# A change to a kernel

A Trainium2 kernel in raw Bass. Each change is traced through the code before it is run; then its result is given, and at the end why.

## The inputs

From the reference program:

~~~python
D_MODEL = 1024
BATCH = 1
SEQ = 256
DEPTH = 1
DEC_BATCH = 1
DEC_SEQ = 64
PAST_LEN = 128
CHUNK = 64
GLA_HEADS = 4
GLA_DK = D_MODEL // 2 // GLA_HEADS
GLA_DV = D_MODEL // GLA_HEADS
GLA_RANK = 16
GLA_GATE_NORM = 16.0
GLA_NORM_EPS = 1e-5
RWKV_HEAD = 64
RWKV_DIM = D_MODEL
RWKV_HEADS = RWKV_DIM // RWKV_HEAD
RWKV_W_RANK = 64
RWKV_A_RANK = 64
RWKV_G_RANK = 128
RWKV_GN_EPS = 64e-5
SSM_INNER = 2 * D_MODEL
SSM_HEADDIM = 64
SSM_HEADS = SSM_INNER // SSM_HEADDIM
SSM_GROUPS = 4
SSM_STATE = 128
SSM_CONV = 4
SSM_CONV_DIM = SSM_INNER + 2 * SSM_GROUPS * SSM_STATE
SSM_NORM_EPS = 1e-5
N_EXPERTS = 64
TOP_K = 8
N_EXPERT_GROUPS = 8
TOPK_GROUPS = 4
D_EXPERT = D_MODEL // 4
D_SHARED = D_EXPERT
ROUTED_SCALE = 2.5
MOE_BLOCK = 256
DN_ALPHA = (2.0 * DEPTH) ** 0.25
DN_BETA = (8.0 * DEPTH) ** -0.25
LN_EPS = 1e-5
N_GATE = 3 * D_MODEL
GLA_PROJ = 2 * GLA_HEADS * GLA_DK + 2 * GLA_HEADS * GLA_DV + GLA_RANK
SSM_PROJ = SSM_INNER + SSM_CONV_DIM + SSM_HEADS
~~~

The reference program's inputs, by name, type and shape:

~~~text
x_prompt: float32 [1, 256, 1024]
x_sample: float32 [1, 64, 1024]
state_gla: float32 [1, 1, 4, 128, 256]
state_rwkv: float32 [1, 1, 16, 64, 64]
state_rwkv_shift: float32 [1, 1, 1, 3328]
state_ssm: float32 [1, 1, 32, 64, 128]
state_ssm_conv: float32 [1, 1, 3, 3072]
ln_in_g: float32 [1024]
ln_in_b: float32 [1024]
w_in: float32 [1, 1024, 14640]
gla_wa2: float32 [1, 16, 512]
gla_ba: float32 [1, 512]
gla_norm_g: float32 [1, 256]
gla_wo: float32 [1, 1024, 1024]
rwkv_mu: float32 [1, 3328]
rwkv_w0: float32 [1, 1024]
rwkv_w2: float32 [1, 64, 1024]
rwkv_a0: float32 [1, 1024]
rwkv_a2: float32 [1, 64, 1024]
rwkv_g2: float32 [1, 128, 1024]
rwkv_k_k: float32 [1, 1024]
rwkv_k_a: float32 [1, 1024]
rwkv_r_k: float32 [1, 16, 64]
rwkv_ln_g: float32 [1, 1024]
rwkv_ln_b: float32 [1, 1024]
rwkv_wo: float32 [1, 1024, 1024]
ssm_conv_w: float32 [1, 4, 3072]
ssm_conv_b: float32 [1, 3072]
ssm_dt_bias: float32 [1, 32]
ssm_a_log: float32 [1, 32]
ssm_d: float32 [1, 32]
ssm_norm_g: float32 [1, 2048]
ssm_wo: float32 [1, 2048, 1024]
w_out: float32 [1, 1024, 1024]
ln1_g: float32 [1, 1024]
ln1_b: float32 [1, 1024]
w_router: float32 [1, 1024, 64]
router_bias: float32 [1, 64]
exp_w1: float32 [1, 64, 1024, 256]
exp_w3: float32 [1, 64, 1024, 256]
exp_w2: float32 [1, 64, 256, 1024]
sh_w1: float32 [1, 1024, 256]
sh_w3: float32 [1, 1024, 256]
sh_w2: float32 [1, 256, 1024]
ln2_g: float32 [1, 1024]
ln2_b: float32 [1, 1024]
~~~

## The kernel

This version passes the check below. Parts that the changes do not touch are left out, as marked.

~~~python
import concourse.bass as bass
from concourse import mybir
from contextlib import ExitStack, contextmanager
FP32 = mybir.dt.float32
I32 = mybir.dt.int32
ALU = mybir.AluOpType
ACT = mybir.ActivationFunctionType
AX = mybir.AxisListType
D = 1024
KT = D // 128
NTOK = 320
TT3 = 3
L = 64
# ... lines 14 to 26 left out
HEAD_R, FILL = 4, 8
# ... lines 28 to 30 left out
N_S0 = N_RW + NCH * FILL
# ... lines 32 to 35 left out
V_MU, V_W0, V_A0, V_KK, V_KA, V_RK, V_LNG, V_LNB = 0, 26, 34, 42, 50, 58, 66, 74
# ... lines 37 to 51 left out
def hybrid_layer(nc, io):
    ctx = ExitStack()
    with ctx:
        sems = {}
        def sem(name):
            if name not in sems:
                sems[name] = ctx.enter_context(nc.semaphore(name))
            return sems[name]
# ... lines 60 to 64 left out
        CON = sb("constants", NC)
# ... lines 66 to 69 left out
        REGION = sb("region", 53100 - (NC + NV + NT * 6 + TT3 * D + KT * NTOK))
        ID, ONE, BLK = (CON[:, c:c + 128] for c in (C_ID, C_ONE, C_BLK))
        M2, ML, E = CON[:, C_M2:C_M2 + 128], CON[:, C_ML:C_ML + 64], CON[:, C_E:C_E + 64]
        LH, PM, SEL, TRI = (CON[:, a:a + n] for a, n in ((C_LH, 128), (C_PM, 16), (C_SEL, 32), (C_TRI, 128)))
        at = [0]
        def size(shape):
            n = 1
            for k in shape:
                n *= k
            return n
        def take(*shape):
            n = size(shape)
            v = REGION[:, at[0]:at[0] + n]
            at[0] += n
            return shaped(v, *shape)
        def shaped(v, *shape):
            names = "abcd"[:len(shape)]
            if len(shape) <= 1:
                return v
            return v.rearrange(f"p ({' '.join(names)}) -> p {' '.join(names)}",
                               **{k: s for k, s in zip(names[1:], shape[1:])})
        def vec(a, n, w):
            return VEC[:, a:a + n].unsqueeze(2).to_broadcast([128, n, w])
        def over(ap, n, m, w):
            return ap.unsqueeze(1).to_broadcast([128, n, w])
        def head(ap, h):
            return ap[64 * h:64 * h + 64]
        def half(ap, h):
            return ap[64 * h:64 * h + 64, :, 64 * h:64 * h + 64]
        def bank(b, *shape, n=512):
            return shaped(PS[:, b, 0:n], *shape)
        def banks(b, k, *shape):
            v = PS[:, b:b + k, :].rearrange("p b n -> p (b n)")
            return shaped(v, *shape)
        WR = take(RING, KT, 128)
        STG = take(RING, NCH, CW)
        OT = take(32, NTOK)
        mixer_base = at[0]
        UR, US = take(26, L + 1), take(26, L)
        LOW, GS = take(L), take(L)
        (WS, AS, CS, GP, G, GI, KK, SQ, K2, KA, TA, BQ, BV, YS) = (take(8, L) for _ in range(14))
# ... lines 111 to 117 stand in the diff
        GATE, BVL = take(8, L), take(8, L)
        assert at[0] <= REGION.shape[1], at[0]
        LORA, G2 = (OT[:, 16:].rearrange("p a b -> p (a b)")[:, k * D:k * D + D] for k in range(2))
        at[0] = mixer_base
        UX, UZ, UM = take(24, CW), take(16, L), take(L)
        XC, TMP2, XS_, XD = take(24, L), take(12, L), take(16, L), take(16, L)
        XTBD, XDBD, XEBD = take(16, 128), take(16, 128), take(16, 128)
        BT2, CT, BTM, CBM = take(4, 2, L), take(4, L), take(4, 128), take(4, L)
        T1, AB, LB, DT2, AC2, SELL = take(L), take(L), take(L), take(2, L), take(2, L), take(32)
        DTS, ACS, ALS, EL, NA = take(16), take(16), take(16), take(32), take(1)
        RD, SEG, EBC, YO, YC, SN = take(16, L), take(16, L), take(16, L), take(16, L), take(16, L), take(2048)
        RG, CVO = take(4, L), take(24, HIST)
        assert at[0] <= REGION.shape[1], at[0]
        at[0] = mixer_base
        UG, UA, WA2 = take(24, L), take(L), take(512)
        T4, AB4, LB4, CS4, EG, EI, EE, QD, KI, KE, SCT, RG4 = (take(4, L) for _ in range(12))
        VT, KET, SG, O8, SQO, RR = take(8, 128), take(4, 128), take(4, 256), take(8, L), take(8, L), take(8, L)
        mixer_end = at[0]
        at[0] = mixer_base
        GT = take(24, NCH, L)
        GTF = GT.rearrange("p t c w -> p t (c w)")
        EW = shaped(REGION[:, 0:24576], 2, 12288)
        W13 = [shaped(EW[:, p, 0:8192], 2, 4096) for p in range(2)]
        W2 = [shaped(EW[:, p, 8192:12288], 2, 2048) for p in range(2)]
        at[0] = mixer_end
        assert mixer_base + 24 * NTOK <= mixer_end and 24576 <= mixer_end
        WRT, RB, SCO, CHO, PLACE, TIE3 = take(KT, NE), take(NE), take(3, NE), take(3, NE), take(3, NE), take(3, NE)
        SBI, TIE, TIE2, TRK, GTE, CTOT = (take(NE) for _ in range(6))
        TOP, GSC, GM, CNT, FLAGW = take(NG, 8), take(8), take(8), take(1), take(1)
        INFO, OH, XE = take(3, 2 * NE), take(2, 3, 128), take(KT, 128)
        SIL, HID, HIDT, SHID, GA = take(256), take(256), take(2, 128), take(2, NTOK), take(2)
        LN1, BN1, MV1, RS1 = take(2, D), take(3, 2, 6), take(3, 2), take(3)
        late = at[0]
        MG, MTMP, WOUT = take(8, NTOK), take(2, NTOK), take(KT, D)
        assert at[0] <= REGION.shape[1], at[0]
        at[0] = late
        Y, ACC, LN2, BN2, MV2, RS2 = take(2, D), take(3, D), take(2, D), take(3, 2, 6), take(3, 2), take(3)
        assert at[0] <= REGION.shape[1], at[0]
        IDX = ctx.enter_context(nc.sbuf_tensor("row_index", [128, 2], I32))
        FLAG = ctx.enter_context(nc.sbuf_tensor("overflow", [128, 1], I32))
        ROWS = shaped(REGION[:, 0:24576], TT3, TOPK, D)
        SKIP = 4096
        def convolve(e, k, tmp):
            n = k.stop - k.start
            x = XC[:, k]
            for i in range(4):
                e.tensor_tensor(tmp if i else x, UX[:, k, i:i + L], vec(V_CW + 24 * i + k.start, n, L), ALU.mult)
# ... lines 165 to 168 left out
            e.tensor_tensor(x, x, vec(V_CB + k.start, n, L), ALU.add)
# ... lines 170 to 195 left out
        def _(sp):
# ... lines 197 to 211 left out
            for k in range(2):
                sp.dma_start(LORA[64 * k:64 * k + 64], io['small_w'][64 * k:64 * k + 64, k * D:k * D + D]
                             ).then_inc(sem("small_w_in"), 16)
            sp.dma_start(G2, io['small_w'][:, 2 * D:3 * D]).then_inc(sem("small_w_in"), 16)
# ... lines 216 to 225 left out
            def fill_weights(c, fs):
                for f in fs:
                    weights(c * (FILL // RING) + (N_RW + f) // RING, (N_RW + f) % RING)
# ... lines 229 to 233 left out
                sp.wait_ge(sem("last_rows"), 1 + s)
                sp.dma_start(io['out_shift'][s], SHO).then_inc(sem("last_rows_out"), 16)
            chunk_rows(0)
            for c in range(NPC - 1):
                chunk_rows(c + 1)
                fill_weights(c, range(FILL))
            shift_out(0)
            chunk_rows(NPC)
            fill_weights(NPC - 1, range(FILL))
# ... lines 243 to 245 left out
            fill_weights(NPC, range(RING, FILL))
# ... lines 247 to 257 left out
            sp.wait_ge(sem("rw_vtok"), NCH)
# ... lines 259 to 263 left out
            sp.wait_ge(sem("last_rows_out"), 32)
# ... lines 265 to 279 left out
                sp.wait_ge(sem("last_rows"), 3 + s)
# ... lines 281 to 297 left out
            sp.wait_ge(sem("last_rows_out"), 64)
# ... lines 299 to 382 left out
            sp.wait_ge(sem("pair_done"), NE // 2)
            with overflow(sp):
                with sp.Fori(0, NE // 2) as m:
                    sp.wait_ge(sem("pair_done"), m * (NBLK - 1) + NE // 2)
                    for i in range(2):
                        up_weights(m * 2 + i, 0, i)
                        down_weights(m * 2 + i, 0, i)
            sp.wait_ge(sem("rows_over"), 1)
            for t in range(TT3):
                w = 128 if t < 2 else 64
                sp.dma_start(ROWS[0:w, t, :, :], slots[t * 1024:t * 1024 + w * 8, :].rearrange("(p k) d -> p k d", k=8)
                             ).then_inc(sem(f"slots_in{t}"), 16)
            for t in range(TT3):
                sp.wait_ge(sem("y_ready"), t + 1)
                w = 128 if t < 2 else 64
                sp.dma_start(io['out_y'][t, 0:w], ACC[0:w, t, :]).then_inc(sem("y_out"), 16)
            sp.wait_ge(sem("y_out"), 16 * TT3)
        @block.tensor
        def _(pe):
            mm, turned = nc.tensor.matmul, nc.tensor.transpose
            def project(m, i):
                n = m * RING + i
                pe.wait_ge(sem(f"weights_in{i}"), (m + 1) * 16)
                pe.wait_ge(sem("tile_moved"), n + 1)
                for k in range(KT):
                    last = mm(PS[:, 6 + i % 2, 0:NTOK], WR[:, i, k, :], H0T[:, k, :], start=(k == 0), stop=(k == KT - 1))
                last.then_inc(sem("tile_done"), 1)
            pe.wait_ge(sem("consts_in"), 16)
            for t in range(TT3):
                w = 128 if t < 2 else 64
                pe.wait_ge(sem("h_ready"), t + 1)
                for k in range(KT):
                    last = turned(bank(2 * t + k // 4, 4, 128)[:, k % 4], H0[:, t, k * 128:k * 128 + 128], ID)
                last.then_inc(sem("h_turned"), 1)
            pe.wait_ge(sem("h0T_ready"), TT3)
            with pe.Fori(0, PRE // RING) as m:
                for i in range(RING):
# ... lines 420 to 429 stand in the diff
                    for h in range(2):
                        last = mm(head(out(j), h), head(lhs(j), h), head(rhs(j), h), **kw)
                return last
            def heads_onto(out, lhs, rhs, first, end):
                for j in range(8):
                    for h in range(2):
                        last = mm(head(out(j), h), head(lhs(j), h), head(rhs(j), h), start=first and j == 0, stop=end,
                                  skip_group_check=True)
                return last
            b = [bank(k, 8, L) for k in range(6)]
# ... lines 440 to 466 stand in the diff
                heads(lambda j: b[2][:, j], lambda j: BIN[:, j], lambda j: E, **full)
                heads(lambda j: b[3][:, j], lambda j: KIN[:, j], lambda j: E, **full).then_inc(sem("rw_bktok"), 1)
                for r in range(6):
                    pe.wait_ge(sem("rw_psk"), c * 6 + (r + 1))
                    if r == 0:
                        pe.wait_ge(sem("rw_lv"), c * 6 + 1)
                    elif r < 5:
                        pe.wait_ge(sem("rw_lva"), c * 4 + r)
                    if r < 5:
                        heads(lambda j: b[4][:, j], lambda j: PTT[:, j, 0], lambda j: PSK[:, r % 2, j],
                              **full).then_inc(sem("rw_power"), 1)
                    pe.wait_ge(sem("rw_lv"), c * 6 + (r + 1))
                    cols = slice(0, 1) if r == 0 else slice(0, 2) if r < 4 else slice(1, 2)
                    heads(lambda j: w[:, j, cols], lambda j: PSK[:, r % 2, j], lambda j: PTT[:, j, cols],
                          **full).then_inc(sem("rw_inverse"), 1)
                    if r < 3:
                        fill(2 + r)
                    if r == 4:
                        fill(5)
                    if r == 0:
                        pe.wait_ge(sem("rw_tok"), one)
                        if ahead:
                            front_lora(c + 1)
# ... lines 490 to 497 stand in the diff
                    pe.wait_ge(sem("state_in"), 16)
                heads_onto(lambda j: b[5][:, j], lambda j: SK[:, j, 0], lambda j: VS[:, j], True, False)
                heads_onto(lambda j: b[5][:, j], lambda j: AR[:, j, 0], lambda j: SS[:, j], False, True
                           ).then_inc(sem("rw_x"), 1)
                pe.wait_ge(sem("rw_tt"), one)
                heads_onto(lambda j: b[0][:, j], lambda j: SS[:, j], lambda j: AR[:, j, 1], True, False)
                heads_onto(lambda j: b[0][:, j], lambda j: VS[:, j], lambda j: SK[:, j, 1], False, False)
# ... lines 505 to 529 stand in the diff
            for n in range(N_S0, N_S0 + HEAD_S // 2):
                project(n // RING, n % RING)
            meet(pe, 2)
            def ssm(c):
                def fill(f):
                    project(c * (FILL_S // RING) + (N_SSM + f) // RING, (N_SSM + f) % RING)
                one = c + 1
                pe.wait_ge(sem("ss_ac"), one)
                pe.wait_ge(sem("ss_state"), one)
                mm(PS[:, 2, 0:32], DT2, SEL, **full)
                mm(PS[:, 2, 32:64], AC2, SEL, **full)
                mm(PS[:, 2, 64:96], ONE, SELL, **full)
                for k in range(2):
                    last = mm(bank(3 + k, 8, L), LH, RD[:, 8 * k:8 * k + 8, :], **full)
                last.then_inc(sem("ss_bc"), 1)
                fill(0)
                pe.wait_ge(sem("ss_xs"), one)
                w = banks(0, 2, 16, L)
                for j in range(16):
                    last = mm(w[:, j], XTBD[:, j], E, **full)
                last.then_inc(sem("ss_xtok"), 1)
                pe.wait_ge(sem("ss_bcs"), one + 1)
                w = bank(5, 4, L, n=256)
                for g in range(4):
                    last = mm(w[:, g], BT2[:, g], CT[:, g], **full)
                pe.wait_ge(sem("ss_seg"), one)
                w = bank(2, 4, 128)
                for g in range(4):
                    last = turned(w[:, g], BT2[:, g].rearrange("p a b -> p (a b)"), ID)
                last.then_inc(sem("ss_cb"), 1)
                fill(1)
                pe.wait_ge(sem("decays"), one)
                pe.wait_ge(sem("ss_state"), one)
                if c is NPC:
                    pe.wait_ge(sem("state_in"), 32)
                w = banks(3, 2, 16, L)
                for j in range(16):
                    last = mm(w[:, j], SN[:, j * 128:j * 128 + 128], CT[:, j // 4], **full)
                pe.wait_ge(sem("ss_mt"), one)
                w = banks(0, 2, 16, L)
                for j in range(16):
                    last = mm(w[:, j], XDBD[:, j], SEG[:, j], **full)
                last.then_inc(sem("mixed"), 1)
                fill(2)
# ... lines 574 to 576 left out
                for j in range(16):
                    last = mm(w[:, j], BTM[:, j // 4], XEBD[:, j], **full)
# ... lines 579 to 581 left out
                for k in range(4):
                    last = mm(w, ONE, YO.rearrange("p (g i) b -> p g i b", i=4)[:, :, k, :], start=(k == 0), stop=(k == 3))
                last.then_inc(sem("square_sums"), 1)
                fill(3)
# ... lines 586 to 594 left out
            def gla(c):
                def fill(f):
                    if c is not NPC:
                        project(c * (FILL_G // RING) + (N_GLA + f) // RING, (N_GLA + f) % RING)
# ... lines 599 to 601 left out
                for j in range(4):
                    last = mm(bank(0, 4, L, n=256)[:, j], WA2[:, j * 128:j * 128 + 128], UA, **full)
# ... lines 604 to 608 left out
                for f in range(3):
                    fill(f)
# ... lines 611 to 615 left out
                for h in range(4):
                    last = mm(bank(0, 4, L, n=256)[0:64, h], KI[:, h], QD[:, h], **full)
# ... lines 618 to 624 left out
                for j in range(8):
                    mm(bank(4, 8, L)[:, j], VT[:, j], SCT[:, j // 2], start=True, stop=False)
                    last = mm(bank(4, 8, L)[:, j], SG[:, j // 2, (j % 2) * 128:(j % 2) * 128 + 128], QD[:, j // 2],
# ... lines 628 to 630 left out
                for h in range(4):
                    last = mm(w[:, h], KET[:, h], VT[:, 2 * h:2 * h + 2], **full)
                last.then_inc(sem("state_sums"), 1)
                fill(3)
                pe.wait_ge(sem("squares"), NCH + one)
                for k in range(2):
                    last = mm(bank(5, 4, L, n=256), ONE, SQO.rearrange("p (g i) b -> p g i b", i=2)[:, :, k, :],
# ... lines 638 to 644 left out
            def merge_part(d, q, b):
                pe.wait_ge(sem(f"weights_in{q}"), d * 16 + 16 * ((NT + RING - 1 - q) // RING + 1))
                for k in range(KT):
                    last = mm(PS[:, b, 0:NTOK], WR[:, q, k, :], OT[:, 8 * q + k, :],
# ... lines 649 to 670 left out
            def w_out(t):
                w = 128 if t < 2 else 64
                for h in range(2):
                    for k in range(KT):
                        last = mm(PS[0:w, 2 * t + h, :], MG[:, k, t * 128:t * 128 + w], WOUT[:, k, h * 512:h * 512 + 512],
                                  start=(k == 0), stop=(k == KT - 1))
                last.then_inc(sem("w_out_done"), 1)
            def route(t):
# ... lines 679 to 684 left out
                for k in range(KT):
                    last = mm(PS[0:w, 2 * t, 0:NE], H0T[:, k, t * 128:t * 128 + w], WRT[:, k, :], start=(k == 0), stop=(k == KT - 1))
# ... lines 687 to 695 left out
            for f in (2, 3, 0, 1):
                if f == 0:
                    pe.wait_ge(sem("scores"), TT3)
                for k in range(KT):
                    last = mm(PS[:, 4 + f, 0:NTOK], w13[:, k, f * 128:f * 128 + 128], H0T[:, k, :],
# ... lines 701 to 703 left out
            for t in range(TT3):
                for u in range(t + 1):
                    last = mm(PS[:, 3, t * NE:t * NE + NE], TRI if u == t else ONE, CHO[:, u, :], start=(u == 0), stop=(u == t))
            for u in range(TT3):
                last = mm(PS[:, 3, 192:192 + NE], ONE, CHO[:, u, :], start=(u == 0), stop=(u == TT3 - 1))
# ... lines 709 to 711 left out
            for t in range(TT3):
                w = 128 if t < 2 else 64
                pe.wait_ge(sem("shared_free"), t + 1)
                for h in range(2):
                    for f in range(2):
                        last = mm(PS[0:w, 4 + 2 * (t % 2) + h, :], SHID[:, f, t * 128:t * 128 + w],
# ... lines 718 to 723 left out
            def gather(n, m, p, h):
# ... lines 725 to 727 left out
                for k in range(4):
                    for t in range(TT3):
                        last = mm(bank(h, 4, 128)[:, k], H0[:, t, (4 * h + k) * 128:(4 * h + k) * 128 + 128], OH[:, p, t, :],
# ... lines 731 to 733 left out
                else:
                    for t in range(TT3):
                        last = mm(PS[:, 4, 0:4], OH[:, p, t, :], INFO[:, t, bass.ds(m * 4, 4)], start=(t == 0), stop=(t == TT3 - 1))
                    last.then_inc(sem("x_done"), 1)
            def hidden(n, p, loads):
# ... lines 739 to 741 left out
                for k in range(KT):
                    for i in range(2):
                        last = mm(PS[tiles(i), 2, :], XE[:, k, tiles(i)], W13[p][:, i, k * 512:k * 512 + 512],
# ... lines 745 to 751 left out
            def down(n, p, loads):
# ... lines 753 to 756 left out
                for h in range(2):
                    for f in range(2):
                        for i in range(2):
                            last = mm(PS[tiles(i), 5 + h, :], HIDT[:, f, tiles(i)],
# ... lines 761 to 788 left out
        def _(act):
            def a_(out, in_, f, **kw):
                return nc.scalar.activation(out, in_, f, **kw)
            def root(x, asked, n, done):
                act.wait_ge(sem(asked), n)
                a_(x, x, ACT.Sqrt)
                act.drain().then_inc(sem(done), 1)
            for t in range(TT3):
                w = 128 if t < 2 else 64
                root(RS[:, t:t + 1], "ln_var", t + 1, "ln_rstd")
# ... lines 799 to 823 left out
                    last = a_(half(out, h), src[64 * h:64 * h + 64, :, :], func)
                return last
            b = [bank(k, 8, L) for k in range(6)]
            def front_low(c):
                act.wait_ge(sem("rw_us"), c + 1)
                a_(LOW[0:64, :], US[0:64, 24, :], ACT.Tanh)
                a_(LOW[64:128, :], US[64:128, 24, :], ACT.Copy)
                a_(GS, US[:, 25, :], ACT.Sigmoid)
                act.drain().then_inc(sem("rw_low"), 1)
            def front_decay(c):
                act.wait_ge(sem("rw_wa"), c + 1)
                a_(WS, WS, ACT.Sigmoid)
                a_(AS, AS, ACT.Sigmoid)
                act.drain().then_inc(sem("rw_sig"), 1)
            def front_exp(c):
                act.wait_ge(sem("rw_cs"), c + 1)
                a_(G, CS, ACT.Exp, scale=-DECAY)
                a_(GI, CS, ACT.Exp, scale=DECAY)
                a_(GP, GP, ACT.Exp, scale=-DECAY)
                act.drain().then_inc(sem("rw_exp"), 1)
            def rwkv(c, late, ahead):
                def fill(f):
                    move(c * (FILL // RING) + (N_RW + f) // RING, (N_RW + f) % RING)
                one, w = c + 1, banks(0, 2, 8, 2, L)
                a_(GSL, GS, ACT.Copy)
                act.wait_ge(sem("rw_vtok"), one)
                a_(VS, b[5], ACT.Copy)
                fill(0)
                fill(1)
                act.wait_ge(sem("rw_bktok"), one)
                a_(BTOK, b[2], ACT.Copy)
                a_(KTOK, b[3], ACT.Copy)
                act.drain().then_inc(sem("rw_tok"), 1)
                for r in range(4):
                    act.wait_ge(sem("rw_inverse"), c * 6 + (r + 1))
                    a_(PTT[:, :, 0, :], w[:, :, 0], ACT.Copy)
                    act.drain().then_inc(sem("rw_lva"), 1)
# ... lines 861 to 867 stand in the diff
                        root(TA, "rw_varc", c, "rw_rstd")
                    if r == 1 and ahead:
                        front_decay(c + 1)
                act.wait_ge(sem("rw_late"), one)
                act.wait_ge(sem("rw_gate"), one)
                a_(GATE, b[5], ACT.Copy)
                act.drain().then_inc(sem("rw_gated"), 1)
                if ahead:
                    front_exp(c + 1)
                fill(5)
                fill(6)
                for f in range(7, FILL):
                    fill(f)
            for n in range(PRE, N_RW):
# ... lines 882 to 888 stand in the diff
                rwkv(c, True, True)
            rwkv(NPC, True, False)
            root(TA, "rw_varc", NCH, "rw_rstd")
            for n in range(N_S0, N_S0 + HEAD_S // 2):
                move(n // RING, n % RING)
            meet(act, 2)
            a_(NA, VEC[:, V_ALOG:V_ALOG + 1], ACT.Exp)
            act.drain().then_inc(sem("gates_ready"), 1)
            nc.scalar.sem_inc(sem("ss_bcs"), 1)
            def softplus(c):
                act.wait_ge(sem("softplus_in"), c + 1)
                a_(LB, AB, ACT.Exp, scale=-1.0)
                act.drain()
                a_(LB, LB, ACT.Ln, bias=1.0)
                act.drain().then_inc(sem("softplus_out"), 1)
            def ssm(c):
                def fill(f):
                    move(c * (FILL_S // RING) + (N_SSM + f) // RING, (N_SSM + f) % RING)
                one = c + 1
                act.wait_ge(sem("ss_conv"), one)
                a_(XS_, XC[:, 0:16], ACT.Silu)
                diag(XTBD, XC[:, 0:16], ACT.Silu)
                act.drain().then_inc(sem("ss_xs"), 1)
                for k in range(2):
                    a_(BT2[:, :, k, :], XC[:, 16:20], ACT.Silu)
                a_(CT, XC[:, 20:24], ACT.Silu)
                act.drain().then_inc(sem("ss_bcs"), 1)
                fill(0)
                act.wait_ge(sem("ss_z_in"), one * 16)
                a_(UZ, UZ, ACT.Silu)
                act.drain().then_inc(sem("gate_silu"), 1)
                act.wait_ge(sem("ss_seg"), one)
                a_(EBC, banks(3, 2, 16, L), ACT.Exp)
                a_(SEG, SEG, ACT.Exp)
                a_(EL, EL, ACT.Exp)
                a_(ALS, ALS, ACT.Exp)
                act.drain().then_inc(sem("decays"), 1)
                if c is not NPC:
                    softplus(c + 1)
                fill(1)
# ... lines 929 to 931 left out
                fill(2)
# ... lines 933 to 935 left out
                root(RG, "variance", one, "rstd")
                fill(3)
# ... lines 938 to 948 left out
            def gla(c):
                def fill(f):
                    if c is not NPC:
                        move(c * (FILL_G // RING) + (N_GLA + f) // RING, (N_GLA + f) % RING)
# ... lines 953 to 963 left out
                fill(0)
# ... lines 965 to 969 left out
                fill(1)
                a_(RR, UG[:, 16:24, :], ACT.Silu)
                act.drain().then_inc(sem("gate_silu"), 1)
                fill(2)
                root(RG4, "variance", NCH + one, "rstd")
                fill(3)
# ... lines 976 to 985 left out
            def h1_root(t):
                root(RS1[:, t:t + 1], "ln_var", TT3 + t + 1, "ln_rstd")
# ... lines 988 to 1041 left out
            for t in range(TT3):
                w = 128 if t < 2 else 64
                root(RS2[0:w, t:t + 1], "ln_var", 2 * TT3 + t + 1, "ln_rstd")
        @block.vector
        def _(dve):
            def tt(out, a, b, op):
                return dve.tensor_tensor(out, a, b, op)
            def ts(out, a, s1, s2, op0, op1=None):
                return dve.tensor_scalar(out, a, s1, s2, op0, op1) if op1 is not None else \
                    dve.tensor_scalar(out, a, s1, s2, op0)
            def stt(out, a, s, b, op0, op1):
                return dve.scalar_tensor_tensor(out=out, in0=a, scalar=s, in1=b, op0=op0, op1=op1)
            mul, add, sub, mx = ALU.mult, ALU.add, ALU.subtract, ALU.max
            def layer_norm(X, t, g, b, n_ln, BN=BN, MV=MV, RS=RS, w=128, eps=1e-5):
                X, BN, MV, RS, g, b = X[0:w], BN[0:w], MV[0:w], RS[0:w], g[0:w], b[0:w]
                for k in range(2):
                    dve.bn_stats(BN[:, t, k, :], X[:, t, k * 512:k * 512 + 512])
                dve.drain()
                dve.bn_aggr(MV[:, t, :], BN[:, t, :, :].rearrange("p a b -> p (a b)"))
                dve.drain()
                ts(RS[:, t:t + 1], MV[:, t, 1:2], eps, None, add)
                dve.drain()
                dve.reciprocal(RS[:, t:t + 1], RS[:, t:t + 1])
                dve.drain().then_inc(sem("ln_var"), 1)
                dve.wait_ge(sem("ln_rstd"), n_ln)
                ts(X[:, t, :], X[:, t, :], MV[:, t, 0:1], RS[:, t:t + 1], sub, mul)
                dve.drain()
                tt(X[:, t, :], X[:, t, :], g, mul)
                dve.drain()
                tt(X[:, t, :], X[:, t, :], b, add)
                return dve.drain()
            dve.memset(STG, 0.0)
            dve.drain().then_inc(sem("stage_zero"), 1)
            dve.wait_ge(sem("ln_in"), 32)
            for t in range(TT3):
                if t < 2:
                    dve.wait_ge(sem("x_rest" if t else "x_first"), 16)
                layer_norm(H0, t, LNB[:, 0, :], LNB[:, 1, :], t + 1).then_inc(sem("h_ready"), 1)
            dve.memset(MIX, 0.0)
            dve.wait_ge(sem("consts_in"), 16)
            dve.wait_ge(sem("vectors_in"), 32)
            dve.drain().then_inc(sem("rw_ur_free"), 1)
            meet(dve, 1)
            nc.vector.sem_inc(sem("rw_state"), 1)
            dve.wait_ge(sem("consts_in"), 16)
            dve.wait_ge(sem("vectors_in"), 32)
            b = [bank(k, 8, L) for k in range(6)]
            r, k, v = US[:, 0:8, :], US[:, 8:16, :], US[:, 16:24, :]
            def front_rates(c):
                dve.wait_ge(sem("rw_pre"), c + 1)
                tt(WS, b[2], vec(V_W0, 8, L), add)
# ... lines 1093 to 1101 stand in the diff
                dve.tensor_tensor_scan(CS.rearrange("p a b -> p (a b)"), CON[:, C_RST:C_RST + 512],
                                       WS.rearrange("p a b -> p (a b)"), 0.0, mul, add)
                dve.drain()
                tt(GP, CS, WS, sub)
# ... lines 1106 to 1117 stand in the diff
                tt(BQ, BQ, vec(V_RK, 8, L), mul)
                dve.drain().then_inc(sem("rw_bq"), 1)
            def front_bonus(c):
                dve.wait_ge(sem("rw_bonus"), c + 1)
                tt(BV, b[3], v, mul)
            def late_root():
                dve.reciprocal(TA, TA)
                dve.drain().then_inc(sem("rw_varc"), 1)
            def rwkv(c, late, ahead):
                one = c + 1
                dve.wait_ge(sem("rw_exp"), one)
                stt(AR[:, :, 0, :], KK, -1.0, GP, mul, mul)
                tt(AR[:, :, 1, :], r, G, mul)
                dve.drain().then_inc(sem("rw_ar"), 1)
                tt(BIN, KA, GI, mul)
                tt(KIN, K2, GI, mul)
                dve.drain().then_inc(sem("rw_ops"), 1)
                dve.tensor_copy(GLAST, G[:, :, L - 1])
                dve.wait_ge(sem("rw_scores"), c * 2 + 1)
                for k2 in range(2):
                    tt(SB[:, 4 * k2:4 * k2 + 4].rearrange("p a b c -> p a (b c)"),
                       bank(k2, 4, 128), over(M2, 4, 0, 128), mul)
                dve.drain().then_inc(sem("rw_masked"), 1)
                dve.wait_ge(sem("rw_scores"), c * 2 + 2)
                for k2 in range(2):
                    tt(SK[:, 4 * k2:4 * k2 + 4].rearrange("p a b c -> p a (b c)"),
                       bank(2 + k2, 4, 128), over(M2, 4, 0, 128), mul)
                dve.drain().then_inc(sem("rw_masked"), 1)
                dve.tensor_copy(PTT[:, :, 0, :], SB[:, :, 0, :])
                tt(PTT[:, :, 1, :], SB[:, :, 0, :], over(E, 8, 0, L), add)
                dve.drain().then_inc(sem("rw_lv"), 1)
                dve.wait_ge(sem("rw_p0"), one)
                w = banks(0, 2, 8, 2, L)
                dve.tensor_copy(PSK[:, 0], b[4])
                dve.drain().then_inc(sem("rw_psk"), 1)
                for rd in range(5):
                    dve.wait_ge(sem("rw_power"), c * 5 + (rd + 1))
                    dve.tensor_copy(PSK[:, (rd + 1) % 2], b[4])
                    dve.drain().then_inc(sem("rw_psk"), 1)
                    dve.wait_ge(sem("rw_inverse"), c * 6 + (rd + 1))
                    if rd:
                        if rd < 4:
                            dve.wait_ge(sem("rw_lva"), c * 4 + (rd + 1))
                        tt(PTT[:, :, 1, :], PTT[:, :, 1, :], w[:, :, 1], add)
                        dve.drain().then_inc(sem("rw_lv"), 1)
                    else:
                        nc.vector.sem_inc(sem("rw_lv"), 1)
                    if rd == 0 and late:
                        late_root()
                    if rd == 1 and ahead:
                        front_rates(c + 1)
                    if rd == 2 and ahead:
                        front_sums(c + 1)
# ... lines 1171 to 1178 stand in the diff
                dve.wait_ge(sem("rw_sa"), one)
# ... lines 1180 to 1186 stand in the diff
                tt(SS, SS, GLAST.unsqueeze(2).to_broadcast([128, 8, L]), mul)
# ... lines 1188 to 1193 stand in the diff
                dve.drain()
                tt(SQ, YS, YS, mul)
                dve.drain().then_inc(sem("rw_ysq"), 1)
                dve.wait_ge(sem("rw_var"), one)
                ts(TA, b[4], 1.0 / 64, 64e-5, mul, add)
                dve.drain()
            front_rates(0)
            front_sums(0)
            front_keys(0)
            front_bonus(0)
            rwkv(0, False, True)
            for c in range(1, NPC):
                rwkv(c, True, True)
            dve.wait_ge(sem("state_in"), 16)
            rwkv(NPC, True, False)
            late_root()
            dve.wait_ge(sem("state_out"), 32)
            meet(dve, 2)
            def neg_exp_a():
                dve.wait_ge(sem("gates_ready"), 1)
                ts(NA, NA, -1.0, None, mul)
            neg_exp_a()
            dve.memset(SN, 0.0)
            dve.drain().then_inc(sem("ss_state"), 1)
            nc.vector.sem_inc(sem("ss_z_free"), 1)
            dve.wait_ge(sem("zeroed"), 1)
            def step_in(c):
                dve.wait_ge(sem("rows_in"), c * 16 + 16)
                ts(T1, UM, VEC[:, V_DTB:V_DTB + 1], None, add)
                dve.drain()
                stt(AB, T1, -1.0, T1, mul, mx)
                dve.drain().then_inc(sem("softplus_in"), 1)
            def step_out(c):
                dve.wait_ge(sem("softplus_out"), c + 1)
                for k in range(2):
                    stt(DT2[:, k], T1, 0.0, LB, mx, add)
                dve.drain().then_inc(sem("rows_free"), 1)
                ts(T1, DT2[:, 0], NA, None, mul)
# ... lines 1232 to 1235 left out
                ts(SELL, SEL, AC2[:, 0, L - 1:L], None, mul)
                tt(RD, over(AC2[:, 0], 16, 0, L), PM.unsqueeze(2).to_broadcast([128, 16, L]), mul)
                dve.drain().then_inc(sem("ss_ac"), 1)
            def ssm(c):
# ... lines 1240 to 1250 left out
                ts(SEG, SEG, 0.0, None, ALU.min)
# ... lines 1252 to 1291 left out
                ts(RG, bank(5, 4, L, n=256), 1.0 / 512, 1e-5, mul, add)
                dve.drain()
                dve.reciprocal(RG, RG)
# ... lines 1295 to 1299 left out
                tt(OT[:, 16:32, bass.ds(c * L, L)], YC, vec(V_SNG, 16, L), mul)
# ... lines 1301 to 1313 left out
            def gla(c):
                one = c + 1
                dve.wait_ge(sem("gl_pre"), one)
                tt(T4, bank(0, 4, L, n=256), vec(V_BA, 4, L), add)
                dve.drain()
                stt(AB4, T4, -1.0, T4, mul, mx)
                dve.drain().then_inc(sem("softplus_in"), 1)
                dve.wait_ge(sem("softplus_out"), NCH + one)
                stt(T4, T4, 0.0, LB4, ALU.min, sub)
# ... lines 1323 to 1329 left out
                stt(QD, UG[:, 0:4], GLA_SCALE, EG, mul, mul)
# ... lines 1331 to 1351 left out
                ts(RG4, bank(5, 4, L, n=256), 1.0 / 256, 1e-5, mul, add)
                dve.drain()
                dve.reciprocal(RG4, RG4)
# ... lines 1355 to 1360 left out
                for i in range(2):
                    ts(o4[:, :, i], o4[:, :, i], VEC[:, V_GNG + i:V_GNG + i + 1], None, mul)
# ... lines 1363 to 1392 left out
            def h1(t):
                w = 128 if t < 2 else 64
                dve.wait_ge(sem("w_out_done"), t + 1)
                stt(H0[0:w, t, :], H0[0:w, t, :], ALPHA, banks(2 * t, 2, D)[0:w], mul, add)
                dve.drain()
                layer_norm(H0, t, LN1[:, 0, :], LN1[:, 1, :], TT3 + t + 1, BN1, MV1, RS1).then_inc(sem("h_ready"), 1)
            def choose(out, x, th, k, n):
                ts(out, x, th, None, ALU.is_gt)
                ts(TIE[:, 0:n], x, th, None, ALU.is_equal)
# ... lines 1402 to 1407 left out
                ts(TRK[:, 0:n], TRK[:, 0:n], float(k), None, ALU.is_le)
# ... lines 1409 to 1413 left out
            def route(t):
# ... lines 1415 to 1426 left out
                ts(GM, GM, -1.0, 1e30, add, mul)
# ... lines 1428 to 1440 left out
                ts(CNT, CNT, 1e-30, None, mx)
                dve.drain()
                dve.reciprocal(CNT, CNT)
                dve.drain()
                ts(INFO[:, t, 0:2 * NE:2], GTE, CNT, 2.5, mul, mul)
                dve.tensor_tensor_scan(TRK, CHO[:, t, :], CON[:, C_ONE:C_ONE + NE], 0.0, add, mul)
                dve.drain()
                ts(TRK, TRK, VEC[:, V_TOK8 + t:V_TOK8 + t + 1], -1.0 - SKIP, add, add)
# ... lines 1449 to 1463 left out
            ts(PLACE, bank(3, 8, NE)[:, 0:3], 1.0, None, mul)
            dve.tensor_copy(CTOT, PS[:, 3, 192:192 + NE])
            ts(TIE3, CHO, -1e4, 1e4, mul, add)
            dve.drain()
            tt(PLACE, PLACE, TIE3, add)
            dve.tensor_reduce(CNT, CTOT, AX.X, mx)
            dve.drain()
            ts(CNT, CNT, float(CAP), None, ALU.is_gt)
# ... lines 1472 to 1474 left out
            for t in range(TT3):
                w = 128 if t < 2 else 64
                dve.wait_ge(sem("shared_out"), t + 1)
                stt(ACC[0:w, t, :], H0[0:w, t, :], ALPHA, banks(4 + 2 * (t % 2), 2, D)[0:w], mul, add)
# ... lines 1479 to 1483 left out
            def onehot(m, p, b):
                for t in range(TT3):
                    for i in range(2):
                        ts(OH[:, p, t, 64 * i:64 * i + 64], CON[:, C_IOTA + CAP * b:C_IOTA + CAP * b + CAP],
                           PLACE[:, t, bass.ds(m * 2 + i, 1)], None, ALU.is_equal)
                dve.drain().then_inc(sem("onehot"), 1)
            def x_step(n, p):
# ... lines 1491 to 1493 left out
                for i in range(2):
                    q = slice(64 * i, 64 * i + 64)
                    dve.tensor_copy(GA[q, p:p + 1], PS[q, 4, 2 * i:2 * i + 1])
                    ts(IDX[q, p:p + 1], PS[q, 4, 2 * i + 1:2 * i + 2], float(SKIP), None, add)
# ... lines 1498 to 1502 left out
            def y_step(n, p):
                dve.wait_ge(sem("pair_done"), n + 1)
                ts(Y[:, p, 0:512], PS[:, 5, :], GA[:, p:p + 1], None, mul)
# ... lines 1506 to 1537 left out
        def _(pool):
# ... lines 1539 to 1541 left out
            r, k, v = US[:, 0:8, :], US[:, 8:16, :], US[:, 16:24, :]
            ptt, mul, add, sub = pool.tensor_tensor, ALU.mult, ALU.add, ALU.subtract
            def front_shift(c, sample=False):
                pool.wait_ge(sem("rw_ur_in"), c * 16 + 16)
                ptt(US, UR[:, :, 0:L], UR[:, :, 1:L + 1], sub)
                pool.drain()
                ptt(US, US, vec(V_MU, 26, L), mul)
                pool.drain()
                ptt(US, US, UR[:, :, 1:L + 1], add)
                if sample:
                    pool.wait_ge(sem("last_rows_out"), 16)
                pool.tensor_copy(SHO, UR[:, :, L])
                pool.drain().then_inc(sem("rw_us"), 1)
                nc.gpsimd.sem_inc(sem("rw_ur_free"), 1)
                ptt(KK, k, vec(V_KK, 8, L), mul)
                pool.drain()
                ptt(SQ, KK, KK, mul)
                pool.drain().then_inc(sem("rw_sq"), 1)
            def late_out(c):
# ... lines 1561 to 1563 left out
                ptt(YS, YS, vec(V_LNG, 8, L), mul)
                pool.drain()
                ptt(YS, YS, vec(V_LNB, 8, L), add)
                pool.drain()
                ptt(YS, YS, BVL, add)
                pool.drain()
                pool.wait_ge(sem("rw_gated"), c + 1)
                ptt(OT[:, 0:8, bass.ds(c * L, L)], YS, GATE, mul)
                pool.drain()
            def rwkv(c, late, ahead, sample=False):
                pool.wait_ge(sem("rw_ops"), c + 1)
                pool.wait_ge(sem("rw_vtok"), c + 1)
                if ahead:
# ... lines 1577 to 1579 left out
                pool.tensor_copy(BVL, BV)
# ... lines 1581 to 1585 left out
            nc.gpsimd.sem_inc(sem("last_rows"), 1)
            rwkv(NPC - 1, True, True, True)
            nc.gpsimd.sem_inc(sem("last_rows"), 1)
# ... lines 1589 to 1601 left out
            def ssm(c, ahead=True, sample=False):
                pool.wait_ge(sem("ss_xs"), c + 1)
                pool.tensor_tensor(XD, XS_, vec(V_DSK, 16, L), ALU.mult)
                pool.drain().then_inc(sem("ss_xd"), 1)
                if ahead:
# ... lines 1607 to 1611 left out
                        pool.wait_ge(sem("last_rows_out"), 48)
# ... lines 1613 to 1617 left out
            nc.gpsimd.sem_inc(sem("last_rows"), 1)
            ssm(NPC - 1, True, True)
            nc.gpsimd.sem_inc(sem("last_rows"), 1)
# ... lines 1621 to 1675 left out
def _layout(i):
# ... lines 1677 to 1699 left out
    for at, name in ((V_MU, 'rwkv_mu'), (V_W0, 'rwkv_w0'), (V_A0, 'rwkv_a0'), (V_KK, 'rwkv_k_k'), (V_KA, 'rwkv_k_a'),
# ... lines 1701 to 1773 left out
~~~

## The check

Each version is built for the chip and then run in the instruction-level simulator with its race detector on. The run must end, and the outputs must be finite and agree with the reference within bounds. A version can fail by a data race, a semaphore race, a deadlock, NaN or inf, wrong values, a read of memory that it has not written, or a refusal by the build. The simulator fills memory that was never written with NaN and refuses most reads of bytes that still belong to an earlier tile.

## Change 1, to the kernel above

~~~diff
--- before.py
+++ after.py
@@ -111,7 +111,7 @@
         AR = take(8, 2, L)
         BIN, KIN, BTOK, KTOK, TT = (take(8, L) for _ in range(5))
         VS, XS, SAS, SS = (take(8, L) for _ in range(4))
-        PSK = take(2, 8, L)
+        PSK, RN = take(2, 8, L), take(8, L)
         SB, SK = take(8, 2, L), take(8, 2, L)
         PTT = take(8, 2, L)
         SHO, GLAST, GSL = take(26), take(8), take(L)
@@ -420,10 +420,6 @@
                     project(m, i)
             meet(pe, 1)
             pe.wait_ge(sem("small_w_in"), 48)
-            def pairs(out, lhs, rhs, **kw):
-                for j in range(8):
-                    last = mm(out(j), lhs(j), rhs(j), **kw)
-                return last
             full = dict(start=True, stop=True)
             def heads(out, lhs, rhs, **kw):
                 for j in range(8):
@@ -440,27 +436,35 @@
             def front_lora(c):
                 pe.wait_ge(sem("rw_low"), c + 1)
                 for j in range(8):
-                    for h in range(2):
-                        last = mm(b[2 + h][:, j], LORA[64 * h:64 * h + 64, j * 128:j * 128 + 128],
-                                  LOW[64 * h:64 * h + 64], **full)
+                    for q in range(2):
+                        for h in range(2):
+                            o = j * 128 + 64 * (h ^ q)
+                            last = mm(head(b[2 + h][:, j], h ^ q), LORA[64 * h:64 * h + 64, o:o + 64], head(LOW, h), **full)
                 last.then_inc(sem("rw_pre"), 1)
                 pe.wait_ge(sem("rw_sq"), c + 1)
                 mm(bank(5), BLK, SQ.rearrange("p a b -> p (a b)"), **full).then_inc(sem("rw_ss"), 1)
             def front_bonus(c):
                 pe.wait_ge(sem("rw_bq"), c + 1)
                 mm(bank(3), BLK, BQ.rearrange("p a b -> p (a b)"), **full).then_inc(sem("rw_bonus"), 1)
+            def values(c):
+                pe.wait_ge(sem("rw_us"), c + 1)
+                heads(lambda j: b[5][:, j], lambda j: US[:, 16 + j], lambda j: E, **full).then_inc(sem("rw_vtok"), 1)
             def rwkv(c, ahead):
                 def fill(f):
                     project(c * (FILL // RING) + (N_RW + f) // RING, (N_RW + f) % RING)
                 one = c + 1
-                pe.wait_ge(sem("rw_us"), one)
-                heads(lambda j: b[5][:, j], lambda j: US[:, 16 + j], lambda j: E, **full).then_inc(sem("rw_vtok"), 1)
                 fill(0)
+                if c == 0:
+                    fill(1)
+                    pe.wait_ge(sem("rw_ssc"), 1)
+                    values(0)
+                    front_bonus(0)
                 pe.wait_ge(sem("rw_ops"), one)
                 w = banks(0, 2, 8, 2, L)
                 for u, lhs in ((w, BIN), (banks(2, 2, 8, 2, L), KIN)):
                     heads(lambda j: u[:, j], lambda j: lhs[:, j], lambda j: AR[:, j], **full).then_inc(sem("rw_scores"), 1)
-                fill(1)
+                if c > 0:
+                    fill(1)
                 pe.wait_ge(sem("rw_masked"), c * 2 + 1)
                 heads(lambda j: b[4][:, j], lambda j: SB[:, j, 0], lambda j: E, **full).then_inc(sem("rw_p0"), 1)
                 pe.wait_ge(sem("rw_masked"), c * 2 + 2)
@@ -490,8 +494,11 @@
                     if r == 3:
                         if ahead:
                             pe.wait_ge(sem("rw_ssc"), c + 2)
-                        pairs(lambda j: b[5][:, j], lambda j: G2[:, j * 128:j * 128 + 128], lambda j: GSL,
-                              **full).then_inc(sem("rw_gate"), 1)
+                        for j in range(8):
+                            for q in range(2):
+                                o = j * 128 + 64 * q
+                                last = mm(head(b[5][:, j], q), G2[:, o:o + 64], GSL, **full)
+                        last.then_inc(sem("rw_gate"), 1)
                 pe.wait_ge(sem("rw_gated"), one)
                 pe.wait_ge(sem("rw_state"), one)
                 if c == NPC:
@@ -505,25 +512,24 @@
                 pe.wait_ge(sem("rw_xs"), one)
                 heads(lambda j: b[4][:, j], lambda j: TT[:, j], lambda j: XS[:, j], **full).then_inc(sem("rw_sa"), 1)
                 heads_onto(lambda j: b[2][:, j], lambda j: KTOK[:, j], lambda j: VS[:, j], True, False)
-                if ahead:
-                    front_bonus(c + 1)
                 fill(6)
                 pe.wait_ge(sem("rw_sas"), one)
                 heads_onto(lambda j: b[2][:, j], lambda j: BTOK[:, j], lambda j: SAS[:, j], False, True
                            ).then_inc(sem("rw_st"), 1)
                 heads_onto(lambda j: b[0][:, j], lambda j: SAS[:, j], lambda j: SB[:, j, 1], False, True
                            ).then_inc(sem("rw_y"), 1)
+                if ahead:
+                    front_bonus(c + 1)
                 fill(7)
-                for f in range(8, FILL):
-                    fill(f)
                 pe.wait_ge(sem("rw_ys"), one)
                 mm(bank(3), BLK, YS.rearrange("p a b -> p (a b)"), **full).then_inc(sem("rw_mean"), 1)
+                if ahead:
+                    values(c + 1)
                 pe.wait_ge(sem("rw_ysq"), one)
                 mm(bank(4), BLK, SQ.rearrange("p a b -> p (a b)"), **full).then_inc(sem("rw_var"), 1)
             for n in range(PRE, N_RW):
                 project(n // RING, n % RING)
             front_lora(0)
-            front_bonus(0)
             for c in range(NPC):
                 rwkv(c, True)
             rwkv(NPC, False)
@@ -861,7 +867,7 @@
                     if r == 0 and ahead:
                         front_low(c + 1)
                     if r == 2 and ahead:
-                        root(SAS, "rw_ssc", c + 2, "rw_rn")
+                        root(RN, "rw_ssc", c + 2, "rw_rn")
                     if r < 3:
                         fill(2 + r)
                     if r == 0 and late:
@@ -882,7 +888,7 @@
                 move(n // RING, n % RING)
             front_low(0)
             front_decay(0)
-            root(SAS, "rw_ssc", 1, "rw_rn")
+            root(RN, "rw_ssc", 1, "rw_rn")
             front_exp(0)
             rwkv(0, False, True)
             for c in range(1, NPC):
@@ -1093,9 +1099,9 @@
                 tt(AS, b[3], vec(V_A0, 8, L), add)
                 dve.drain().then_inc(sem("rw_wa"), 1)
                 dve.wait_ge(sem("rw_ss"), c + 1)
-                ts(SAS, b[5], 1e-24, None, mx)
-                dve.drain()
-                dve.reciprocal(SAS, SAS)
+                ts(RN, b[5], 1e-24, None, mx)
+                dve.drain()
+                dve.reciprocal(RN, RN)
                 dve.drain().then_inc(sem("rw_ssc"), 1)
             def front_sums(c):
                 dve.wait_ge(sem("rw_sig"), c + 1)
@@ -1106,12 +1112,12 @@
                 dve.drain().then_inc(sem("rw_cs"), 1)
             def front_keys(c):
                 dve.wait_ge(sem("rw_rn"), c + 1)
-                tt(KK, KK, SAS, mul)
+                tt(KK, KK, RN, mul)
                 dve.drain()
                 tt(KA, KK, AS, mul)
-                stt(SAS, AS, -1.0, vec(V_KA, 8, L), add, mul)
-                dve.drain()
-                stt(K2, SAS, 1.0, k, add, mul)
+                stt(RN, AS, -1.0, vec(V_KA, 8, L), add, mul)
+                dve.drain()
+                stt(K2, RN, 1.0, k, add, mul)
                 dve.drain()
                 tt(BQ, r, K2, mul)
                 dve.drain()
@@ -1171,8 +1177,6 @@
                 dve.wait_ge(sem("rw_inverse"), c * 6 + 6)
                 tt(TT, w[:, :, 1], PTT[:, :, 1, :], add)
                 dve.drain().then_inc(sem("rw_tt"), 1)
-                if ahead:
-                    front_keys(c + 1)
                 dve.wait_ge(sem("rw_x"), one)
                 dve.tensor_copy(XS, b[5])
                 dve.drain().then_inc(sem("rw_xs"), 1)
@@ -1180,7 +1184,7 @@
                 dve.tensor_copy(SAS, b[4])
                 dve.drain().then_inc(sem("rw_sas"), 1)
                 if ahead:
-                    front_bonus(c + 1)
+                    front_keys(c + 1)
                 dve.wait_ge(sem("rw_st"), one)
                 tt(SS, SS, b[2], add)
                 dve.drain()
@@ -1188,6 +1192,8 @@
                 dve.drain().then_inc(sem("rw_state"), 1)
                 dve.wait_ge(sem("rw_y"), one)
                 dve.tensor_copy(YS, b[0])
+                if ahead:
+                    front_bonus(c + 1)
                 dve.drain().then_inc(sem("rw_ys"), 1)
                 dve.wait_ge(sem("rw_mean"), one)
                 stt(YS, b[3], -1.0 / 64, YS, mul, add)
~~~

### Trace

1. Hunks, in order.
 - (a) Layout: `RN = take(8, L)` after `PSK`, which moves `SB` and everything after it up by 512 elements.
 - (b) `pairs` is removed.
 - (c) `front_lora` is split into 64-column outputs in banks 2 and 3. `values` (bank 5, `rw_vtok`) is new. The chunk 0 prologue is reordered, and so is `fill(1)`.
 - (d) The gate product is split in halves of bank 5.
 - (e) PE `front_bonus(c+1)` (bank 3) goes after `rw_y`, `values(c+1)` goes after `rw_mean`, and an empty fill loop and the early `front_bonus(0)` are dropped.
 - (f) ACT takes the root of `RN` instead of `SAS`.
 - (g) DVE uses `RN` as scratch. `front_keys` goes after `rw_sas` and `front_bonus` after the `YS` copy.

2. Space. Offsets from `mixer_base`: UR 1690, US to 3354, LOW/GS to 3482, fourteen tiles to 10650, AR to 11674, five tiles to 14234, four to 16282, PSK to 17306, RN to 17818, SB/SK to 19866, PTT to 20890, SHO/GLAST/GSL to 20988, GATE/BVL to 22012. With CW = 67 and HIST = 3, the SSM layout on the same base ends at 22785. It is larger and already fits, so the assert holds.

3. `RN` as an operand. DVE writes it (`ts(RN, b[5], ...)`, reciprocal, `rw_ssc`). ACT takes the root after `rw_ssc` and increments `rw_rn`; DVE reads it in `front_keys`, then reuses it as scratch. `K2` reads it after a drain. Each write has its wait, and no byte is read before being written.

4. LoRA split. For j=0: (h,q)=(0,0) reads LORA rows 0-63, columns 0-63, and writes bank 2 partitions 0-63. (1,0) takes o=64 and writes bank 3 partitions 64-127. (0,1) takes o=64 and writes bank 2 partitions 64-127. (1,1) takes o=0 and writes bank 3 partitions 0-63. For j=7 the highest column is 1023. Together they form the old products. Could two row tiles meet in one bank and quadrant, which the Trainium skill's PSUM page calls a collision? Row half 0 writes bank 2 only and row half 1 bank 3 only. The earlier `heads` outputs there were read by ACT before `rw_tok`, which PE waits for at r == 0. Closed.

5. Gate split. `G2[:, o:o+64]` has K=128 and M=64, and `head(b[5][:, j], q)` receives columns 128j+64q, the same values. For a chunk ahead, bank 5's sums were read before `rw_ssc`; in chunk 4 the last user was ACT's `VS` copy, before `rw_tok`. The printed use of `pairs` is replaced too.

6. Prologue, chunk 0. PE runs `front_lora(0)`, fill(0), fill(1), waits for `rw_ssc` 1, then values(0), front_bonus(0). ACT reaches `rw_exp` without `rw_vtok`: low, decay, root, exp. DVE reaches `rw_bq` through `rw_rn` and then waits for `rw_bonus`, which PE gives. Could fill(1) block, since ACT moves fill(0) only after `rw_vtok`? Project N_RW+1 needs `tile_moved` N_RW+2; ACT has moved N_RW tiles. With two starting credits, as banks 6 and 7 suggest, it proceeds. The line giving the credits is left out; with one credit it would hang.

7. Bank 5 afterwards. `values(0)` follows `rw_ssc`, so DVE has finished reading the sums. `values(c+1)` follows `rw_xs` and `rw_ys`, so X has been read. ACT copies it to `VS` after `rw_vtok`. With a chunk ahead, the next PE write to bank 5 is the `front_lora` sum at r == 0, after `rw_tok`, which follows that copy. `VS(c)` was read by matmuls issued before `values(c+1)`, and the Trainium skill's TensorE page says matmuls complete in order, so ACT's overwrite is safe.

8. End of a chunk, c=1. DVE increments `rw_sas` 2 and runs `front_keys(2)` (`rw_rn` 3 comes from ACT's r == 2), giving `rw_bq` 3. PE gives `rw_st` 2, `rw_y` 2, then waits for `rw_bq` 3 and gives `rw_bonus` 3. DVE copies `YS`, multiplies bank 3 into `BV`, drains, increments `rw_ys`. PE then writes the mean into bank 3. The read precedes the overwrite and no cycle exists. For chunk 3 the same runs with c+1=4; chunk 4 has no ahead part.

9. The earlier `rw_vtok` weakens pool's wait: it no longer implies the `rw_var` matmul of the previous chunk. Pool's `front_shift` overwrites `SQ`, which that matmul reads. Pool also waits for `rw_ops` c+1, and DVE reaches that only after waiting for `rw_var` of chunk c-1. Closed. `US` is likewise safe: `front_keys`, `front_bonus` and the AR product precede `rw_ops` on DVE with drains, and ACT's `front_low` precedes `rw_exp`.

10. `BV`: its write moves later on DVE and no DVE wait before it is removed, so an earlier ordering against pool's `BVL` copy remains. `values(c+1)` needs `rw_us` c+2, which pool gives inside its `rwkv(c)` after `rw_ops`, before needing anything new.

11. SP waits for `rw_vtok` NCH, now raised in chunk 3. If a load into k's bytes follows, are k's readers done? DVE's `front_keys(4)` and `front_bonus(4)` precede the `rw_ys` that PE waited for. PE's `US` reads are covered by this count. The r read for AR was not covered by this count in the old code either. The loads themselves are left out.

12. The moved tail. SHO goes from 20378 (inside YC) to 20890, inside SN (20409-22457), which DVE clears just after `meet(dve, 2)`. SHO's last outgoing DMA must be complete by then. SP waits `last_rows_out` 32, but whether this precedes a meeting that includes SP is left out. The printed lines show no conflict. The engine-only buffers are covered by the meeting.

13. Weighing. No printed line fails. The riskiest new access is `values(c+1)` into bank 5 ahead of the next chunk, closed by PE's `rw_xs` and `rw_ys` before it and `rw_tok` after it. What remains are the unseen credits of `tile_moved` and SHO against SN. The forecast is a pass, with a race at SHO as the main alternative.

Verdict before the run: it passes the check (chance of passing: 80 in 100).

### Result

The version failed with a data race.

~~~text
RaceCondition: Single-core race (core 0)
WRITE(region) without proper synchronization with prior op READ(region) that updates last_rows_out to 32, but this WRITE only waited on last_rows_out >= 16. The prior op is SDMA packets on HWDGE queue of SP (qSPDynamicHW) engines 0,1,2,3,4,5,6,7,8,9,10,11,12,13,14,15 (#95 on engine 0).
Prior Instruction I-238 :  SP DMACopy wait:S[last_rows]>=2 out=[dt.float32@out_shift_set+3328:[[26, 128], [1, 26]]] in=[dt.float32@region_set+36566:[[44757, 128], [1, 26]]] queue=qSPDynamicHW mode=Copy oob_is_err=True cce_op=AluOpType.bypass single_packet=False ant_dge_precooked=True  update:S[last_rows_out]+=16
Current Instruction I-7340 : DVE Memset out=[dt.float32@region_set+36085:[[44757, 128], [1, 2048]]] mode=Const constant=0 
~~~

## Trying a fix

Steps 12 and 13 found this: the 26-element DMA read at 36566 is SHO, inside the 2048-element DVE memset of SN from 36085, ordered only to `last_rows_out` 16. A repair can separate those bytes; placing RN after BVL restores SHO's old place, without another wait.

~~~diff
--- before.py
+++ after.py
@@ -112,9 +112,9 @@
         BIN, KIN, BTOK, KTOK, TT = (take(8, L) for _ in range(5))
         VS, XS, SAS, SS = (take(8, L) for _ in range(4))
-        PSK, RN = take(2, 8, L), take(8, L)
+        PSK = take(2, 8, L)
         SB, SK = take(8, 2, L), take(8, 2, L)
         PTT = take(8, 2, L)
         SHO, GLAST, GSL = take(26), take(8), take(L)
-        GATE, BVL = take(8, L), take(8, L)
+        GATE, BVL, RN = take(8, L), take(8, L), take(8, L)
         assert at[0] <= REGION.shape[1], at[0]
         LORA, G2 = (OT[:, 16:].rearrange("p a b -> p (a b)")[:, k * D:k * D + D] for k in range(2))
~~~

SHO returns to 20378-20404, inside YC and below SN at 20409, as in the passing kernel; the total stays 22012. RN takes 21500-22012, inside SN, but only DVE and ACT touch it, and DVE waits for `rw_rn` before its last uses and the memset. PE, pool and DMA never use RN. The remaining risk is a later fault, such as YC against SHO if the left-out ordering changed, or the SSM loads behind the earlier `rw_vtok`. Chance of passing: 88 in 100.

The patched version passed the check.

The pass confirms that separating SHO from SN removes the reported race, and no later fault shows. The patch cures it: the DMA's source and the memset no longer share bytes, no wait is added, and nothing of the change is given up. YC's writes over SHO still rest on left-out ordering that the check accepts. Another repair, not tried, is a DVE wait for `last_rows_out` 32 before the memset. The patched version was not run on a chip.

## Why change 1 failed

The rule comes from the DMA page of the Trainium skill: only the full completion count shows that a DMA has finished. The engine that overwrites its source is safe with that count on its path, or with other bytes to write.

Before the change no wait protected this memset. The layout did: `SHO` ended five elements below `SN`, inside `YC`, which is written later in the SSM part, likely behind SP's wait for 32; the deciding lines are left out.

A chip has the same unordered pair and could store zeros in `out_shift` if the transfer were late; not run.

The trace in hindsight. Step 12 found the exact overlap ("inside SN (20409-22457), which DVE clears just after `meet(dve, 2)`") and then wrote "The printed lines show no conflict". It had noted that the order of SP's wait for 32 and the meeting is left out, and then counted that open question as safe.

The printed waits argued against that. DVE passes `state_out` 32, `meet(dve, 2)` and `gates_ready`. In the RWKV part pool's only printed wait on `last_rows_out` is for 16, and the only printed wait for 32 is SP's, which the message shows does not reach the memset. A meeting of the compute engines alone would order the engines, not a DMA's read of `SHO`.

Step 13 then ranked `values(c+1)` as the riskiest access and SHO as an alternative. Step 2 had the right offsets but used them only for the total. The `tile_moved` doubt in step 6 was not reported, and the patched version keeps that prologue unchanged. The banks, products and reordered waits closed in steps 4 to 9 are also unchanged there.

To carry over. When a new tile shifts later ones in a region reused by the next phase, compare each shifted buffer that a DMA reads or writes with the next phase's writes to the same bytes. Where they overlap, a wait for that DMA's full count on the path to the writer is enough, and so is placing the new tile after the buffer so that it does not move.
